# A change to a kernel

A Trainium2 kernel in raw Bass. Each change is traced through the code before it is run; then its result is given, and at the end why.

## The inputs

From the reference program:

~~~python
D_MODEL = 1024
BATCH = 1
SEQ = 256
DEPTH = 1
DEC_BATCH = 8
DEC_SEQ = 16
PAST_LEN = 512
CHUNK = 64
Q_BLOCK = 128
TOK_BLOCK = 128
EPS = 1e-6
H_A = 8
KVH_A = 2
GRP_A = H_A // KVH_A
DH_A = 64
H_IDX = 8
D_IDX = 64
TOPK_MAX = 256
H_B = 4
DK_B = 64
DV_B = 128
ROT_BASE = 10000.0
W_A = H_A * DH_A
W_B = H_B * DV_B
D_MIX = W_A + W_B
SPLIT_SIZES = (H_A * DH_A, KVH_A * DH_A, KVH_A * DH_A, H_IDX * D_IDX, D_IDX, H_IDX,
               H_B * DK_B, H_B * DK_B, H_B * DV_B, W_B)
D_IN = H_A * DH_A + 2 * KVH_A * DH_A + H_IDX * D_IDX + D_IDX + H_IDX + 2 * H_B * DK_B + H_B * DV_B + W_B
N_KEYS = 128
N_EXPERTS = N_KEYS * N_KEYS
PEER_HEADS = 8
PEER_TOPK = 16
D_PKEY = 256
D_PHALF = D_PKEY // 2
kernel_name = 'hybrid_dsa_retention_peer_stream_step'
_drawn_inputs = setup_inputs
def setup_inputs(seed: int = 0) -> dict:
    key = jax.random.key(seed)
    ks = jax.random.split(key, 16)
    def nrm(k, shape, s):
        return jax.random.normal(k, shape, jnp.float32) * s
    return {
        'x_prompt': nrm(ks[0], (BATCH, SEQ, D_MODEL), 1.0),
        'x_sample': nrm(ks[1], (DEC_BATCH, DEC_SEQ, D_MODEL), 1.0),
        'cache_attn_k': nrm(ks[2], (DEPTH, DEC_BATCH, PAST_LEN, KVH_A, DH_A), 1.0),
        'cache_attn_v': nrm(ks[3], (DEPTH, DEC_BATCH, PAST_LEN, KVH_A, DH_A), 1.0),
        'cache_idx_k': nrm(ks[4], (DEPTH, DEC_BATCH, PAST_LEN, D_IDX), 1.0),
        'state_retention': nrm(ks[5], (DEPTH, DEC_BATCH, H_B, DK_B, DV_B), 0.5),
        'ln1_g': 1.0 + nrm(ks[6], (DEPTH, D_MODEL), 0.02),
        'w_in': nrm(ks[7], (DEPTH, D_MODEL, D_IN), D_MODEL ** -0.5),
        'w_out': nrm(ks[8], (DEPTH, D_MIX, D_MODEL), D_MIX ** -0.5),
        'ln2_g': 1.0 + nrm(ks[9], (DEPTH, D_MODEL), 0.02),
        'peer_w_query': nrm(ks[10], (DEPTH, D_MODEL, PEER_HEADS * D_PKEY), D_MODEL ** -0.5),
        'peer_keys1': nrm(ks[11], (DEPTH, N_KEYS, D_PHALF), D_PHALF ** -0.5),
        'peer_keys2': nrm(ks[12], (DEPTH, N_KEYS, D_PHALF), D_PHALF ** -0.5),
        'peer_u': nrm(ks[13], (DEPTH, N_EXPERTS, D_MODEL), D_MODEL ** -0.5),
        'peer_v': nrm(ks[14], (DEPTH, N_EXPERTS, D_MODEL), PEER_HEADS ** -0.5),
        'ln_final_g': 1.0 + nrm(ks[15], (D_MODEL,), 0.02),
    }
def setup_inputs(seed=0):
    import zlib
    import numpy as np
    out = dict(_drawn_inputs(seed))
    spreads = {}
    factors = {}
    for name, (base, spread) in spreads.items():
        noise = np.random.default_rng([zlib.crc32(name.encode()), seed]).standard_normal(out[name].shape)
        drawn = base * np.exp(spread * noise) if base else spread * noise
        out[name] = jnp.asarray(drawn.astype(out[name].dtype))
    for name, factor in factors.items():
        out[name] = (out[name] * factor).astype(out[name].dtype)
    return out
~~~

## The kernel

This version passes the check below. Parts that the changes do not touch are left out, as marked.

~~~python
from contextlib import ExitStack
import numpy as np
import concourse.bass as bass
from concourse import mybir
F32 = mybir.dt.float32
BF16 = mybir.dt.bfloat16
U32 = mybir.dt.uint32
ALU = mybir.AluOpType
ACT = mybir.ActivationFunctionType
AX = mybir.AxisListType
P = 128
D = 1024
KC = D // P
TILES = 3
NTOK = TILES * P
STREAMS, STEPS, PAST = 8, 16, 512
HA, KVH, GRP, DH = 8, 2, 4, 64
HI = 8
HB, DK, DV = 4, 64, 128
CHUNK = 64
TOPK = (64, 64, 132)
KEYS = (128, 256, 640)
NKV = 2 * P + DH + HI
HP, KP, NK = 8, 16, 128
UNITS = TILES * HP
G = 8
GROUPS = KP // G
EPS = 1e-6
TAKEN = -3.39e38
BARRED = -3.0e38
OFF = -1.0e30
LG = [float(np.log(np.float32(1.0) - np.float32(2.0) ** np.float32(-5.0 - h))) for h in range(HB)]
# ... lines 33 to 51 left out
    half = (t // STEPS % 2)[None, :] == (t[:, None] // DK)
# ... lines 53 to 63 left out
def build(nc, a, o):
    with ExitStack() as ctx:
        def sb(name, shape, dt=F32):
            return ctx.enter_context(nc.sbuf_tensor(name, shape, dt))
        def sem(name):
            return ctx.enter_context(nc.semaphore(name))
# ... lines 70 to 97 left out
        ps = ctx.enter_context(nc.psum_tensor("ps", [P, 8, 512], F32))
        psf = ps[:, :, :].rearrange("p b n -> p (b n)")
        rowf = rows[:, :, :].rearrange("p g n -> p (g n)")
        wtf = wt[:, :, :].rearrange("p s n -> p (s n)")
        SLOT = KC * 512
        def at(region, off, n):
            return region[:, off:off + n]
# ... lines 105 to 125 left out
        WZ = 8 * 144
# ... lines 127 to 133 left out
        mixT = at(wtf, 2 * SLOT, KC * NTOK).rearrange("p (c t) -> p c t", c=KC)
        am1 = at(wtf, 2 * SLOT + 3072, 512).rearrange("p (h i) -> p h i", h=HB)
        am2 = at(wtf, 2 * SLOT + 3584, 512).rearrange("p (h i) -> p h i", h=HB)
        prod = at(wtf, 3 * SLOT, 1024).rearrange("p (e i q h d) -> p e i q h d", e=2, i=2, q=2, h=HB)
        s0 = at(wtf, 3 * SLOT, 2048).rearrange("p (q h v) -> p q h v", q=4, h=HB)
        prob = at(wtf, 3 * SLOT + 2048, 1280).rearrange("p (b n) -> p b n", b=2)
        selb = at(wtf, 3 * SLOT + 3328, 512).bitcast(BF16).rearrange("p (b k t) -> p b k t", b=STREAMS, k=8)
        snp = at(wtf, 3 * SLOT + 3840, 256).rearrange("p (q v) -> p q v", q=2)
        probT = at(wtf, 4 * SLOT + 2048, 1280).rearrange("p (b n) -> p b n", b=2)
        dmask_s = at(wtf, 3 * SLOT + 2048, 512)
        kz = at(wtf, 4 * SLOT + 2048, 2048).rearrange("p (q h e d) -> p q h e d", q=4, h=HB, e=2)
        ckv = [at(wtf, 4 * SLOT + b % 7 * 1024, 1024) if b in (0, 1, 7) else
               at(rowf, 12288 + (b - 2) * 1024, 1024) if b < 5 else at(rowf, (b - 5) * 1024, 1024)
               for b in range(STREAMS)]
        PLACE = (2, 3, 4, 0, 1, 5, 6, 7)
        row = [rows[:, place, :] for place in PLACE]
        diag = dmask[:, :, :].rearrange("p h (i n) -> p (h i) n", n=P)
        gfb = at(wtf, 2048, D)
        rot = at(work, 3072, TILES * 512).rearrange("p (t h e d) -> p t h e d", t=TILES, h=2 * HB, e=2)
        h2 = (at(work, 0, D), at(wtf, 1024, D))
        h2T = at(work, 1024, D).rearrange("p (c t) -> p c t", c=KC)
        qT = at(work, 2048, 512).rearrange("p (b e t) -> p b e t", b=2, e=2)
        rest = (at(work, 2560, P), at(work, 4480, P))
        cand = at(work, 2688, 256)
        cand2 = at(work, 2944, 256)
        hot = at(work, 3200, 512).rearrange("p (e k r) -> p e k r", e=2, k=KP)
        hoti = at(work, 3712, 512).rearrange("p (e k r) -> p e k r", e=2, k=KP)
        top = at(work, 4224, 32).rearrange("p (e k) -> p e k", e=2)
        topi = at(work, 4256, 32).bitcast(U32).rearrange("p (e k) -> p e k", e=2)
        topf = at(work, 4288, 32).rearrange("p (e k) -> p e k", e=2)
        best = at(work, 4320, KP)
        besti = at(work, 4336, KP).bitcast(U32)
        rank = at(work, 4352, 32).bitcast(U32).rearrange("p (e k) -> p e k", e=2)
        rankf = at(work, 4384, 32).rearrange("p (e k) -> p e k", e=2)
        half_id = at(work, 4416, 32).rearrange("p (e k) -> p e k", e=2)
        ebest = at(work, 4448, 2 * KP).rearrange("p (b k) -> p b k", b=2)
        NAMES = ["kv", "qi", "qa", "vb", "gb", "qkb", "out0", "out1", "q0", "q1", "q2", "q3"]
        w_in = {n: sem("w_" + n) for n in NAMES}
# ... lines 172 to 177 left out
        sqd, msd, rsd, hready, x1_done = (sem(n) for n in ("squares", "mean_square", "rstd", "h_ready", "x1_done"))
        ht_ps, ht_act, ht_dve = sem("ht_ps"), sem("ht_act"), sem("ht_dve")
# ... lines 180 to 190 left out
        wout, h2t_ps, h2t_act, h2t_dve = sem("wout"), sem("h2t_ps"), sem("h2t_act"), sem("h2t_dve")
        q_ps, q_sb, sc2_ps, topped, best_set, gexp, picked = (sem(n) for n in (
            "q_ps", "q_sb", "sc2_ps", "topped", "best_set", "gexp", "picked"))
        staged, seen, dotted, gelued, diagd, acc, y_init, y_read, y_out = (sem(n) for n in (
            "staged", "seen", "dotted", "gelued", "diagd", "acc", "y_init", "y_read", "y_out"))
        landed = [sem(f"landed{s}") for s in range(G)]
        chain = sem("dve_chain")
        slot_of = {"kv": 0, "qi": 1, "qa": 2, "vb": 3, "gb": 4, "qkb": 5, "out0": 0, "out1": 1,
                   "q0": 5, "q1": 3, "q2": 4, "q3": 2}
        width = {"kv": NKV}
        def wv(name):
            w = width.get(name, 512)
            return wt[:, slot_of[name], 0:KC * w].rearrange("p (c n) -> p c n", c=KC)
        def load_w(eng, name):
            w = width.get(name, 512)
            eng.dma_start(wt[:, slot_of[name], 0:KC * w], a["w_" + name]).then_inc(w_in[name], 16)
        UN = ([("kv", "n", t) for t in range(TILES)] + [("qi", "t", j) for j in range(4)]
              + [("qa", "t", g) for g in range(GRP)] + [("vb", "n", t) for t in range(TILES)]
              + [("qkb", "n", t) for t in range(TILES)] + [("gb", "n", t) for t in range(TILES)])
        QKB = 14
        def taken(n):
            if QKB <= n < QKB + TILES:
                return proj_dve, n - QKB + 1
            return proj_act, n + 1 - (TILES if n > QKB else 0)
        PROMPT_ATT = 2 * GRP
        ATT = [(t, g) for t in range(2) for g in range(GRP)] + [(2, b) for b in range(STREAMS)]
        def q_psum(u):
            return ps[:, 2 + u % 2, 0:256] if u else ps[:, 7, 0:256]
        def sc_psum(u):
            return ps[:, 4 + u % 2, 0:256] if u else ps[:, 7, 256:512]
        PROMPT_AFTER = {11: (0,), 12: (1,), 13: (2,), 14: (3, 4), 15: (5, 6), 16: (7,)}
        block = ctx.enter_context(nc.Block())
        @block.sync
        def _(sp):
            sp.dma_start(x[:, 0, :], a["x"][0]).then_inc(x_in[0], 16)
            sp.dma_start(g1b, a["ln1_g"].partition_broadcast(P)).then_inc(g1_in, 16)
            sp.dma_start(ident[:], a["ident"]).then_inc(ident_in, 16)
            sp.dma_start(half4[:], a["half"]).then_inc(ident_in, 16)
            for t in (1, 2):
                sp.dma_start(x[:, t, :], a["x"][t]).then_inc(x_in[t], 16)
            load_w(sp, "kv")
            load_w(sp, "qi")
            for name, dst in (("e8", e8[:]), ("m16", m16[:]), ("iota", iota[:]), ("kd", kd[:]),
# ... lines 234 to 250 left out
            sp.wait_ge(biased, 3)
            sp.wait_ge(pv_ps, PROMPT_ATT)
            load_w(sp, "out0")
            load_w(sp, "out1")
            sp.wait_ge(proj_act, 3)
            for t in range(TILES):
                for k, (c0, c1) in enumerate(((0, P), (P, 2 * P), (2 * P, 2 * P + DH))):
                    sp.dma_start(o["kv"][t][k], kvnat[:, t, c0:c1]).then_inc(out_done, 16)
            sp.wait_ge(sp_sb, 2)
            sp.dma_start(o["state_p"], snp).then_inc(out_done, 16)
            sp.wait_ge(ss_sb, HB)
            for e in range(2):
                sp.dma_start(o["state_s"][e], s0[64 * e:64 * e + 64, :, :, :]).then_inc(out_done, 16)
            sp.wait_ge(out_done, 16 * 12)
            sp.wait_ge(pv_sb, 2 * len(ATT))
            load_w(sp, "q1")
            load_w(sp, "q2")
            sp.wait_ge(wout, TILES)
            load_w(sp, "q3")
            sp.dma_start(gfb, a["ln_final_g"].partition_broadcast(P)).then_inc(gf_in, 16)
            for t in range(TILES):
                sp.wait_ge(y_out, t + 1)
                sp.dma_start(o["y"][t], x[:, t, :]).then_inc(out_done, 16)
            sp.wait_ge(out_done, 16 * 15)
        @block.gpsimd
        def _(pool):
            def take_rstd(n):
                pool.wait_ge(msd, n + 1)
                pool.tensor_tensor(rstd[:, n:n + 1], ms[:, n:n + 1], half4[:, 0:1], ALU.pow).then_inc(rsd, 1)
# ... lines 280 to 282 left out
            pool.wait_ge(proj, 3)
            pool.memset(at(wtf, 0, TILES * WZ), 0.0).then_inc(wz_zero, 1)
            pool.wait_ge(proj, 7)
            for b in range(STREAMS):
# ... lines 287 to 304 left out
            for b in range(2, STREAMS - 1):
                load_ckv(b)
            pool.wait_ge(pv_ps, PROMPT_ATT + 1)
            load_ckv(STREAMS - 1)
            def gathers(par, g, unit, first=False):
                pool.wait_ge(picked, unit + 1)
                if not first:
                    pool.sem_inc(seen)
                pool.tensor_copy(stage[:, par, :], ids[:, bass.ds(g * G, G)]).then_inc(staged, 1)
                for s in range(G):
                    if s == 0:
                        pool.wait_ge(staged, g + 1)
                        if first:
                            pool.wait_ge(mt_ps, TILES)
                            pool.wait_ge(qzb_set, 2)
                    if s == 3 and first:
                        pool.wait_ge(pv_ps, len(ATT))
                    if s == 7 and first:
                        pool.wait_ge(out_done, 16 * 12)
                    if not first:
                        pool.wait_ge(acc, (g - 1) * G + s + 1)
                    pool.sem_inc(seen)
                    pool.indirect_dma_start(row[s], None, a["uv"], bass.IndirectOffsetOnAxis(
                        ap=stage[:, par, s:s + 1], axis=0)).then_inc(landed[s], 16)
            def span(g0, g1):
                pairs = (g1 - g0) // 2
                with pool.Fori(0, pairs) as i:
                    gathers(1, i * 2 + g0, i + (g0 - 1) // 2)
                    gathers(0, i * 2 + (g0 + 1), i + (g0 + 1) // 2)
                if (g1 - g0) % 2:
                    gathers(1, g1 - 1, (g1 - 1) // 2)
            per_tile = HP * GROUPS
            gathers(0, 0, 0, first=True)
            span(1, 7)
            take_rstd(TILES + 1)
            take_rstd(TILES + 2)
            span(7, per_tile + 5)
            take_rstd(2 * TILES)
            span(per_tile + 5, 2 * per_tile + 5)
            take_rstd(2 * TILES + 1)
            span(2 * per_tile + 5, 3 * per_tile)
            take_rstd(2 * TILES + 2)
        @block.tensor
        def _(pe):
            def mm(out, lhsT, rhs, start=True, stop=True):
                return nc.tensor.matmul(out, lhsT, rhs, start=start, stop=stop)
            def tr(out, in_, k=P):
                return nc.tensor.transpose(out, in_, ident[0:k, 0:k])
            pe.wait_ge(ident_in, 32)
            for t in range(TILES):
                pe.wait_ge(hready, t + 1)
                if t == 2:
                    pe.wait_ge(ht_act, 1)
                    pe.wait_ge(ht_dve, 1)
                for c in range(KC):
                    last = tr(ps[:, 2 * (t % 2) + c // 4, (c % 4) * P:(c % 4 + 1) * P], hnat[:, t % 2, c * P:(c + 1) * P])
                last.then_inc(ht_ps, 1)
            def unit(n):
                name, kind, i = UN[n]
                if i == 0:
                    pe.wait_ge(w_in[name], 16)
                if n == 0:
                    pe.wait_ge(ht_act, TILES)
                    pe.wait_ge(ht_dve, TILES)
                if n >= 2:
                    pe.wait_ge(*taken(n - 2))
                w, bank = wv(name), 6 + n % 2
                for c in range(KC):
                    if kind == "n":
                        last = mm(ps[:, bank, 0:width.get(name, 512)], hT[:, c, i * P:(i + 1) * P], w[:, c, :],
                                  c == 0, c == KC - 1)
                    else:
                        last = mm(ps[:, bank, 0:NTOK], w[:, c, i * P:(i + 1) * P], hT[:, c, :], c == 0, c == KC - 1)
                last.then_inc(proj, 1)
            for n in range(3):
# ... lines 380 to 426 left out
            def att_scores(n):
                t, i = ATT[n]
                b = 2 * (n % 2)
                if n == 0:
                    pe.wait_ge(relued, 24)
                if n == PROMPT_ATT:
                    pe.wait_ge(mt_sb, TILES)
                    pe.wait_ge(sp_sb, 2)
                    pe.wait_ge(sel_set, 1)
                    pe.wait_ge(qzb_set, 2)
                if t < 2:
                    pe.wait_ge(proj_act, 7 + i + 1)
                if i == 0:
                    pe.wait_ge(biased, t + 1)
                if n % PROMPT_ATT >= 2:
                    pe.wait_ge(expd, n - 1)
                if t < 2:
                    for k in range(KVH):
                        r = slice(64 * k, 64 * k + 64)
                        out = ps[:, b + k, 0:KEYS[t]]
                        mm(out, qaT[r, i, t * P:(t + 1) * P], kaT[r, 0:KEYS[t]], True, False)
                        last = mm(out, ident_bf[:], bias[t], False, True)
                else:
                    pe.wait_ge(ckv_in[i], 32)
                    lhs = qzb[:, i, :, :, :]
                    mm(ps[:, b, :], lhs, ckv[i][:, 0:PAST], True, False)
                    mm(ps[:, b, :], selb[:, i, :, :], bias[2][:, 0:512], False, True)
                    mm(ps[:, b + 1, 0:P], lhs, kaT[:, 2 * P:3 * P], True, False)
                    last = mm(ps[:, b + 1, 0:P], selb[:, i, :, :], bias[2][:, 512:640], False, True)
                last.then_inc(sc_ps, 1)
            def att_out(n):
                t, i = ATT[n]
                pe.wait_ge(pscaled, n + 1)
                if n == 0:
                    pe.wait_ge(scored, 3)
                if n == PROMPT_ATT:
                    pe.wait_ge(h2t_act, 1)
                    pe.wait_ge(h2t_dve, 1)
                if n >= 1:
                    pe.wait_ge(pt_sb, n)
                if t < 2:
                    for c in range(t + 1):
                        for k in range(KVH):
                            last = tr(ps[:, 4, c * 256 + k * P:c * 256 + (k + 1) * P],
                                      prob_p[:, n % 2, k * 256 + c * P:k * 256 + (c + 1) * P])
                else:
                    for c in range(5):
                        last = tr(psf[:, 4 * 512 + c * P:4 * 512 + (c + 1) * P], prob[:, n % 2, c * P:(c + 1) * P])
                last.then_inc(pt_ps, 1)
                if n % PROMPT_ATT + 2 < PROMPT_ATT:
                    att_scores(n + 2)
                pe.wait_ge(pt_sb, n + 1)
                if n >= 1:
                    pe.wait_ge(pv_sb, 2 * n)
                if t < 2:
                    for c in range(t + 1):
                        last = mm(ps[:, 5, 0:256], kvnat[:, c, P:2 * P], probT_p[:, n % 2, c * 256:(c + 1) * 256], c == 0, c == t)
                else:
                    for c in range(5):
                        lhs = ckv[i][:, PAST + c * P:PAST + (c + 1) * P] if c < 4 else kvnat[:, 2, P:2 * P]
                        last = mm(ps[:, 6, 0:P], lhs, probT[:, n % 2, c * P:(c + 1) * P], c == 0, c == 4)
                last.then_inc(pv_ps, 1)
            for n in range(7, QKB + TILES):
# ... lines 490 to 492 left out
                for m in PROMPT_AFTER.get(n, ()):
                    att_out(m)
            pe.wait_ge(expd, PROMPT_ATT)
            for t in range(2):
                pe.wait_ge(proj_dve, t + 1)
# ... lines 498 to 508 left out
            pe.wait_ge(rt_sb, 2)
            pe.wait_ge(pt_sb, PROMPT_ATT)
            pe.wait_ge(pv_sb, 2 * PROMPT_ATT)
            for h in range(HB):
                r = slice(64 * (h % 2), 64 * (h % 2) + 64)
# ... lines 514 to 528 left out
            def retained_1():
                pe.wait_ge(s_masked, 3)
                for h in range(HB):
                    mm(ps[:, 1, h * P:(h + 1) * P], am0[:, h, P:2 * P], vb[:, 0, h * P:(h + 1) * P], True, False)
                    last = mm(ps[:, 1, h * P:(h + 1) * P], am1[:, h, :], vb[:, 1, h * P:(h + 1) * P], False, True)
                last.then_inc(o_ps, 1)
            def states_s():
                pe.wait_ge(kdec, 4)
                pe.wait_ge(s_masked, 4)
                pe.wait_ge(*taken(len(UN) - 1))
                for q in range(4):
                    for h in range(HB):
                        last = mm(ps[:, 4 + q, h * P:(h + 1) * P], kz[:, q, h, :, :], vb[:, 2, h * P:(h + 1) * P])
                last.then_inc(ss_ps, 1)
            def retained_2():
                pe.wait_ge(x1_done, 1)
                pe.wait_ge(qz_set, HB)
                pe.wait_ge(s0_in, 32)
                for h in range(HB):
                    mm(ps[:, 2, h * P:(h + 1) * P], am2[:, h, :], vb[:, 2, h * P:(h + 1) * P], True, False)
                    for q in range(4):
                        last = mm(ps[:, 2, h * P:(h + 1) * P], qz[:, h, q * P:(q + 1) * P], s0[:, q, h, :], False, q == 3)
                last.then_inc(o_ps, 1)
            def state_p():
                for q in range(2):
                    for t in range(2):
                        last = mm(ps[:, 3, q * 256:(q + 1) * 256], kdn[:, t, 2 * q:2 * q + 2, :],
                                  vb[:, t, q * 256:(q + 1) * 256], t == 0, t == 1)
                last.then_inc(sp_ps, 1)
            def mix_t(t):
                pe.wait_ge(o_norm, t + 1)
                for c in range(4):
                    last = tr(ps[:, t, c * P:(c + 1) * P], mixnat[:, t, c * P:(c + 1) * P])
                last.then_inc(mt_ps, 1)
            def out_proj(t, bank):
                if t == 0:
                    pe.wait_ge(w_in["out0"], 16)
                    pe.wait_ge(w_in["out1"], 16)
                    pe.wait_ge(mt_sb, 1)
                if t == 2:
                    pe.wait_ge(x1_done, 2)
                for e in range(2):
                    w = wv(f"out{e}")
                    for c in range(KC):
                        last = mm(ps[:, bank + e, :], mixT[:, c, t * P:(t + 1) * P], w[:, c, :], c == 0, c == KC - 1)
                last.then_inc(wout, 1)
            def h2_t(t, bank):
                pe.wait_ge(hready, TILES + t + 1)
                if t == 0:
                    pe.wait_ge(ss_sb, HB)
                else:
                    pe.wait_ge(x1_done, TILES)
                    pe.wait_ge(h2t_act, t)
                    pe.wait_ge(h2t_dve, t)
                for c in range(KC):
                    last = tr(ps[:, bank + c // 4, (c % 4) * P:(c % 4 + 1) * P], h2[t % 2][:, c * P:(c + 1) * P])
                last.then_inc(h2t_ps, 1)
            def query(u):
                t, h = divmod(u, HP)
                if h == 0:
                    pe.wait_ge(h2t_act, t + 1)
                    pe.wait_ge(h2t_dve, t + 1)
                if t == 0 and h % 2 == 0:
                    pe.wait_ge(w_in[f"q{h // 2}"], 16)
                w = wv(f"q{h // 2}")
                for e in range(2):
                    col = (h % 2) * 256 + e * P
                    for c in range(KC):
                        last = mm(q_psum(u)[:, e * P:(e + 1) * P], w[:, c, col:col + P], h2T[:, c, :], c == 0, c == KC - 1)
                last.then_inc(q_ps, 1)
            def query_scores(u):
                if u >= 2:
                    pe.wait_ge(topped, u - 1)
                pe.wait_ge(q_sb, u + 1)
                for e in range(2):
                    last = mm(sc_psum(u)[:, e * P:(e + 1) * P], qT[:, u % 2, e, :], keysT[:, e, :])
                last.then_inc(sc2_ps, 1)
            def y_start(t):
                if t > 0:
                    pe.wait_ge(y_read, t)
                else:
                    pe.wait_ge(topped, 1)
                pe.wait_ge(x1_done, t + 1)
                for e in range(2):
                    last = mm(ps[:, 6 + e, :], ident[:], x[:, t, e * 512:(e + 1) * 512], True, False)
                last.then_inc(y_init, 1)
            def add_expert(n, s, stop=False):
                pe.wait_ge(diagd, n + 1)
                for e in range(2):
                    last = mm(ps[:, 6 + e, :], diag[:, s, :], row[s][:, D + e * 512:D + (e + 1) * 512], False, stop)
                last.then_inc(acc, 1)
                return last
            def picks(u):
                final = u % HP == HP - 1
                if final:
                    for s in range(G):
                        add_expert(u * KP + s, s)
                    for s in range(G):
                        add_expert(u * KP + G + s, s, s == G - 1)
                else:
                    with pe.Fori(0, GROUPS) as i:
                        for s in range(G):
                            add_expert(i * G + (u * KP + s), s)
            mix_t(0)
            out_proj(0, 2)
            retained_1()
            retained_2()
            states_s()
            state_p()
            h2_t(0, 4)
            pe.wait_ge(keys_in, 32)
            query(0)
            query_scores(0)
            mix_t(1)
            mix_t(2)
            att_scores(PROMPT_ATT)
            att_scores(PROMPT_ATT + 1)
            for n in range(PROMPT_ATT, len(ATT)):
                att_out(n)
            pe.wait_ge(expd, len(ATT))
            pe.wait_ge(pv_sb, 2 * len(ATT))
            for u in (1, 2):
                query(u)
                query_scores(u)
            for u in range(UNITS):
                t, h = divmod(u, HP)
                if h == 0:
                    y_start(t)
                picks(u)
                if u + 3 < UNITS:
                    query(u + 3)
                    query_scores(u + 3)
                if u + 1 < TILES:
                    out_proj(u + 1, 0)
                if h == HP - 4 and t + 1 < TILES:
                    h2_t(t + 1, 0)
        @block.scalar
        def _(act):
            def A(*args, **kw):
                return nc.scalar.activation(*args, **kw)
            def copy(out, in_):
                return A(out, in_, ACT.Copy)
            def take_hT(t):
                act.wait_ge(ht_ps, t + 1)
                copy(hT[:, 0:4, t * P:(t + 1) * P], ps[:, 2 * (t % 2), :].rearrange("p (c t) -> p c t", c=4)).then_inc(ht_act, 1)
            for t in range(TILES):
                act.wait_ge(x_in[t], 16)
                if t == 2:
                    act.wait_ge(ht_ps, 1)
                A(hnat[:, t % 2, :], x[:, t, :], ACT.Square, accum_out=sumsq[:, t:t + 1]).then_inc(sqd, 1)
                if t >= 1:
                    take_hT(t - 1)
            take_hT(2)
            def take(n):
                name, kind, i = UN[n]
                act.wait_ge(proj, n + 1)
                src = ps[:, 6 + n % 2, :]
                if name == "kv":
# ... lines 687 to 700 left out
            for m in range(24):
                t, g = divmod(m, 8)
                act.wait_ge(dots, m + 1)
                if m >= 2:
                    act.wait_ge(combined, m - 1)
                k = KEYS[t]
                A(relu[:, m % 2, 0:k], psf[:, 1024 * (m % 2):1024 * (m % 2) + k], ACT.Relu).then_inc(relued, 1)
            def att_exp(n):
                t, i = ATT[n]
                act.wait_ge(smax, n + 1)
                if n == 0:
                    act.wait_ge(combined, 24)
                if n >= 2:
                    act.wait_ge(pt_ps, n - 1)
                c = n % 2
                if t < 2:
                    for k in range(KVH):
                        ins = A(prob_p[:, c, k * 256:k * 256 + KEYS[t]], ps[:, 2 * c + k, 0:KEYS[t]], ACT.Exp,
                                bias=negmax[:, c, k:k + 1], scale=DH ** -0.5, accum_out=esum[:, c, k:k + 1])
                else:
                    ins = A(prob[:, c, :], psf[:, 1024 * c:1024 * c + 640], ACT.Exp,
                            bias=negmax[:, c, 0:1], scale=DH ** -0.5, accum_out=esum[:, c, 0:1])
                ins.then_inc(expd, 1)
            def att_take(n):
                t, i = ATT[n]
                c = n % 2
                act.wait_ge(pt_ps, n + 1)
                if n >= 2:
                    act.wait_ge(pv_ps, n - 1)
                if t < 2:
                    k = 256 * (t + 1)
                    copy(probT_p[:, c, 0:k], ps[:, 4, 0:k]).then_inc(pt_sb, 1)
                else:
                    copy(probT[:, c, :], psf[:, 2048:2048 + 640]).then_inc(pt_sb, 1)
                if n % PROMPT_ATT + 2 < PROMPT_ATT:
                    att_exp(n + 2)
                act.wait_ge(pv_ps, n + 1)
                for k in range(KVH):
                    r = slice(64 * k, 64 * k + 64)
                    if t < 2:
                        copy(mixT[r, i, t * P:(t + 1) * P], ps[r, 5, k * P:(k + 1) * P]).then_inc(pv_sb, 1)
                    else:
                        copy(mixT[r, 0:GRP, 2 * P + i * STEPS:2 * P + (i + 1) * STEPS],
                             ps[r, 6, k * 64:(k + 1) * 64].rearrange("p (g t) -> p g t", g=GRP)).then_inc(pv_sb, 1)
# ... lines 745 to 751 left out
            for t in range(2):
                act.wait_ge(rt_ps, t + 1)
                copy(rT[:, t, :, :], ps[:, t, :].rearrange("p (s t) -> p s t", s=4)).then_inc(rt_sb, 1)
            take(QKB + TILES)
            act.wait_ge(rt_ps, 3)
            copy(qTd, ps[:, 2, :].rearrange("p (h t) -> p h t", h=HB)).then_inc(rt_sb, 1)
            act.wait_ge(rt_ps, 4)
            copy(kTs, ps[:, 3, 0:256].rearrange("p (s t) -> p s t", s=2)).then_inc(rt_sb, 1)
            take(QKB + TILES + 1)
            take(QKB + TILES + 2)
            def square(n, src, scratch):
                A(scratch, src, ACT.Square, accum_out=sumsq[:, n:n + 1]).then_inc(sqd, 1)
            def h2_take(t, bank):
                act.wait_ge(h2t_ps, t + 1)
                copy(h2T[:, 0:4, :], ps[:, bank, :].rearrange("p (c t) -> p c t", c=4)).then_inc(h2t_act, 1)
            def take_q(u):
                act.wait_ge(q_ps, u + 1)
                if u >= 2:
                    act.wait_ge(sc2_ps, u - 1)
                copy(qT[:, u % 2, :, :], q_psum(u).rearrange("p (e t) -> p e t", e=2)).then_inc(q_sb, 1)
            def gate_exp(u):
                act.wait_ge(best_set, u + 1)
                A(ebest[:, u % 2, :], best, ACT.Exp, bias=negbest[:], accum_out=gsum[:, u % 2:u % 2 + 1]).then_inc(gexp, 1)
            def gelus(u):
                with act.Fori(0, GROUPS) as i:
                    for s in range(G):
                        act.wait_ge(dotted, i * G + (u * KP + s + 1))
                        A(zact[:, s:s + 1], zdot[:, s:s + 1], ACT.Gelu).then_inc(gelued, 1)
            def mix_take(t):
                act.wait_ge(mt_ps, t + 1)
                copy(mixT[:, 4:8, t * P:(t + 1) * P], ps[:, t, :].rearrange("p (c t) -> p c t", c=4)).then_inc(mt_sb, 1)
            mix_take(0)
            act.wait_ge(x1_done, 1)
            square(TILES, x[:, 0, :], h2[0])
            act.wait_ge(sp_ps, 1)
            for e in range(2):
                copy(snp[64 * e:64 * e + 64, :, :], ps[64 * e:64 * e + 64, 3, :].rearrange(
                    "p (q e v) -> p q e v", q=2, e=2)[:, :, e, :]).then_inc(sp_sb, 1)
            h2_take(0, 4)
            take_q(0)
            mix_take(1)
            mix_take(2)
            att_exp(PROMPT_ATT)
            att_exp(PROMPT_ATT + 1)
            for n in range(PROMPT_ATT, len(ATT)):
                att_take(n)
                if n == PROMPT_ATT + 2:
                    gate_exp(0)
            take_q(1)
            take_q(2)
            gate_exp(1)
            for u in range(UNITS):
                t, h = divmod(u, HP)
                gelus(u)
                if h == HP - 1:
                    act.wait_ge(y_read, t + 1)
                    square(2 * TILES + t, x[:, t, :], h2[t % 2])
                if u + 2 < UNITS:
                    gate_exp(u + 2)
                if u + 3 < UNITS:
                    take_q(u + 3)
                if u == 2:
                    act.wait_ge(x1_done, TILES)
                    square(TILES + 1, x[:, 1, :], h2[1])
                    act.wait_ge(msd, TILES + 2)
                    square(TILES + 2, x[:, 2, :], h2[1])
                if h == HP - 4 and t + 1 < TILES:
                    h2_take(t + 1, 0)
        @block.vector
        def _(dve):
            V = nc.vector
            count = {}
            def then(ins, s=chain):
                key = s.name
                count[key] = count.get(key, 0) + 1
                ins.then_inc(s, 1)
                dve.wait_ge(s, count[key])
            def mean_square(n):
                dve.wait_ge(sqd, n + 1)
                then(V.tensor_scalar(ms[:, n:n + 1], sumsq[:, n:n + 1], 1.0 / D, EPS, ALU.mult, ALU.add), msd)
            def normed(out, n, t, gain, s):
                dve.wait_ge(rsd, n + 1)
                then(V.scalar_tensor_tensor(out, x[:, t, :], rstd[:, n:n + 1], gain, ALU.mult, ALU.mult), s)
# ... lines 835 to 870 left out
            def att_scale(n):
                t, i = ATT[n]
                c = n % 2
                w = 2 if t < 2 else 1
                dve.wait_ge(expd, n + 1)
                then(V.reciprocal(resum[:, 0:w], esum[:, c, 0:w]))
                if t < 2:
                    then(V.tensor_scalar(prob_p[:, c, 0:KEYS[t]], prob_p[:, c, 0:KEYS[t]], resum[:, 0:1], None, ALU.mult))
                    then(V.tensor_scalar(prob_p[:, c, 256:256 + KEYS[t]], prob_p[:, c, 256:256 + KEYS[t]], resum[:, 1:2], None, ALU.mult), pscaled)
                else:
                    then(V.tensor_scalar(prob[:, c, :], prob[:, c, :], resum[:, 0:1], None, ALU.mult), pscaled)
            def att_step(n):
                if n % PROMPT_ATT + 1 < PROMPT_ATT:
                    att_scale(n + 1)
                if n % PROMPT_ATT + 2 < PROMPT_ATT:
                    att_max(n + 2)
# ... lines 887 to 977 left out
            for k in range(KVH):
                r = slice(64 * k, 64 * k + 64)
                then(V.tensor_copy(qzb[r, :, k, :, :], qaT[r, :, 2 * P:3 * P].rearrange("p g (b t) -> p b g t", b=STREAMS)), qzb_set)
            def carry_states():
                dve.wait_ge(ss_ps, 1)
                dve.wait_ge(o_ps, TILES)
                for h in range(HB):
                    then(V.scalar_tensor_tensor(s0[:, :, h, :], s0[:, :, h, :], float(np.exp(STEPS * LG[h])),
                                                ps[:, 4:8, h * P:(h + 1) * P], ALU.mult, ALU.add), ss_sb)
            def add_mix(t, bank):
                dve.wait_ge(wout, t + 1)
                then(V.tensor_tensor(x[:, t, :], psf[:, bank * 512:(bank + 2) * 512], x[:, t, :], ALU.add), x1_done)
            def h2_take(t, bank):
                dve.wait_ge(h2t_ps, t + 1)
                then(V.tensor_copy(h2T[:, 4:8, :], ps[:, bank + 1, :].rearrange("p (c t) -> p c t", c=4)), h2t_dve)
            def top16_halves(u):
                dve.wait_ge(sc2_ps, u + 1)
                s = [sc_psum(u)[:, e * P:(e + 1) * P] for e in range(2)]
                for e in range(2):
                    ins = V.max(out=top[:, e, 0:8], in_=s[e])
                then(ins)
                for e in range(2):
                    ins = V.match_replace(out=rest[e], in_to_replace=top[:, e, 0:8], in_values=s[e], imm_value=TAKEN)
                then(ins)
                for e in range(2):
                    ins = V.max(out=top[:, e, 8:16], in_=rest[e])
                for e in range(2):
                    ins = V.max_index(topi[:, e, 0:8], top[:, e, 0:8], s[e])
                then(ins, topped)
                for e in range(2):
                    ins = V.max_index(topi[:, e, 8:16], top[:, e, 8:16], rest[e])
                then(ins)
                then(V.tensor_copy(topf, topi))
            def top16_pairs(u):
                c4 = cand.rearrange("p (i j) -> p i j", i=KP)
                then(V.tensor_tensor(c4, top[:, 0, :].rearrange("p (i a) -> p i a", a=1).broadcast_to([P, KP, KP]),
                                     top[:, 1:2, :].broadcast_to([P, KP, KP]), ALU.add))
                if u >= 1:
                    dve.wait_ge(gexp, u)
                then(V.max(out=best[:, 0:8], in_=cand))
                then(V.match_replace(out=cand2, in_to_replace=best[:, 0:8], in_values=cand, imm_value=TAKEN))
                then(V.max(out=best[:, 8:16], in_=cand2))
                then(V.tensor_scalar(negbest[:], best[:, 0:1], -1.0, None, ALU.mult), best_set)
                V.max_index(besti[:, 0:8], best[:, 0:8], cand)
                then(V.max_index(besti[:, 8:16], best[:, 8:16], cand2))
            def top16_ids(u):
                V.tensor_scalar(rank[:, 0, :], besti, 4, None, ALU.logical_shift_right)
                then(V.tensor_scalar(rank[:, 1, :], besti, 15, None, ALU.bitwise_and))
                then(V.tensor_copy(rankf, rank))
                for e in range(2):
                    ins = (V.tensor_tensor(hot[:, e, :, :], rankf[:, e, :].rearrange("p (k a) -> p k a", a=1).broadcast_to([P, KP, KP]),
                                         iota[:].rearrange("p (a r) -> p a r", a=1).broadcast_to([P, KP, KP]), ALU.is_equal))
                then(ins)
                for e in range(2):
                    ins = (V.tensor_tensor(hoti[:, e, :, :], hot[:, e, :, :], topf[:, e:e + 1, :].broadcast_to([P, KP, KP]), ALU.mult))
                then(ins)
                then(V.tensor_reduce(half_id, hoti, AX.X, ALU.add))
                dve.wait_ge(gexp, u + 1)
                then(V.reciprocal(rgsum[:], gsum[:, u % 2:u % 2 + 1]))
                then(V.tensor_scalar(gates[:, u * KP:(u + 1) * KP], ebest[:, u % 2, :], rgsum[:], None, ALU.mult))
                then(V.scalar_tensor_tensor(ids[:, u * KP:(u + 1) * KP], half_id[:, 0, :], float(NK), half_id[:, 1, :],
                                            ALU.mult, ALU.add), picked)
            def top16(u):
                top16_halves(u)
                top16_pairs(u)
                top16_ids(u)
            def picks(u):
                t = u // HP
                def scaled(n, s):
                    dve.wait_ge(gelued, n + 1)
                    V.tensor_scalar(diag[:, s, :], ident[:], zact[:, s:s + 1], gates[:, bass.ds(n, 1)],
                                    ALU.mult, ALU.mult).then_inc(diagd, 1)
                with dve.Fori(0, GROUPS) as i:
                    for s in range(G):
                        dve.wait_ge(landed[s], (i + (u * GROUPS + 1)) * 16)
                        V.tensor_tensor_reduce(row[s][:, 0:D], row[s][:, 0:D], h2[t % 2], 1.0, 0.0, ALU.mult, ALU.add,
                                               zdot[:, s:s + 1]).then_inc(dotted, 1)
                        if s > 0:
                            scaled(i * G + (u * KP + s - 1), s - 1)
                    scaled(i * G + (u * KP + G - 1), G - 1)
            add_mix(0, 2)
            dve.wait_ge(keys_in, 32)
            mean_square(TILES)
            normed(h2[0], TILES, 0, g2b[:], hready)
            group_norm(1)
            carry_states()
            h2_take(0, 4)
            group_norm(2)
            top16_halves(0)
            att_max(PROMPT_ATT)
            att_max(PROMPT_ATT + 1)
            att_scale(PROMPT_ATT)
            for n in range(PROMPT_ATT, len(ATT)):
                att_step(n)
                if n == PROMPT_ATT + 1:
                    top16_pairs(0)
                if n == PROMPT_ATT + 3:
                    top16_ids(0)
            top16(1)
            for u in range(UNITS):
                t, h = divmod(u, HP)
                picks(u)
                if h == HP - 1:
                    dve.wait_ge(acc, (u + 1) * KP)
                    then(V.tensor_copy(x[:, t, :], psf[:, 6 * 512:8 * 512]), y_read)
                if u in (1, 2):
                    add_mix(u, 0)
                if u + 2 < UNITS:
                    top16(u + 2)
                if u == 2:
                    mean_square(TILES + 1)
                    mean_square(TILES + 2)
                if h == HP - 5 and t + 1 < TILES:
                    normed(h2[(t + 1) % 2], TILES + t + 1, t + 1, g2b[:], hready)
                if h == 2 and t > 0:
                    dve.wait_ge(gf_in, 16)
                    normed(x[:, t - 1, :], 2 * TILES + t - 1, t - 1, gfb, y_out)
                if h == HP - 1:
                    mean_square(2 * TILES + t)
                if h == HP - 4 and t + 1 < TILES:
                    h2_take(t + 1, 0)
            normed(x[:, TILES - 1, :], 3 * TILES - 1, TILES - 1, gfb, y_out)
def kernel(x_prompt, x_sample, cache_attn_k, cache_attn_v, cache_idx_k, state_retention, ln1_g, w_in, w_out, ln2_g,
# ... lines 1101 to 1103 left out
    def chunked(w):
        return w.reshape(KC, P, -1).transpose(1, 0, 2).reshape(P, -1)
    w, wo, wq = (np.asarray(v)[0] for v in (w_in, w_out, peer_w_query))
    c_qa, c_kv, c_qi = 0, HA * DH, HA * DH + 2 * KVH * DH
# ... lines 1108 to 1134 left out
    ins = {k: nc.dram_tensor(f"in_{k}", v.shape, mybir.dt.from_np(v.dtype), kind="ExternalInput").ap()
# ... lines 1136 to 1138 left out
    outs = {k: nc.dram_tensor(f"out_{k}", s, F32, kind="ExternalOutput").ap() for k, s in shapes.items()}
# ... lines 1140 to 1151 left out
~~~

## The check

Each version is built for the chip and then run in the instruction-level simulator with its race detector on. The run must end, and the outputs must be finite and agree with the reference within bounds. A version can fail by a data race, a semaphore race, a deadlock, NaN or inf, wrong values, a read of memory that it has not written, or a refusal by the build. The simulator fills memory that was never written with NaN and refuses most reads of bytes that still belong to an earlier tile.

## Change 1, to the kernel above

~~~diff
--- before.py
+++ after.py
@@ -149,6 +149,7 @@
         row = [rows[:, place, :] for place in PLACE]
         diag = dmask[:, :, :].rearrange("p h (i n) -> p (h i) n", n=P)
         gfb = at(wtf, 2048, D)
+        sq = at(wtf, 3072, D)
         rot = at(work, 3072, TILES * 512).rearrange("p (t h e d) -> p t h e d", t=TILES, h=2 * HB, e=2)
         h2 = (at(work, 0, D), at(wtf, 1024, D))
         h2T = at(work, 1024, D).rearrange("p (c t) -> p c t", c=KC)
@@ -214,10 +215,12 @@
             return proj_act, n + 1 - (TILES if n > QKB else 0)
         PROMPT_ATT = 2 * GRP
         ATT = [(t, g) for t in range(2) for g in range(GRP)] + [(2, b) for b in range(STREAMS)]
+        EARLY = 2
         def q_psum(u):
-            return ps[:, 2 + u % 2, 0:256] if u else ps[:, 7, 0:256]
+            return ps[:, 2 + u % 2, 0:256] if u >= EARLY else ps[:, 7, 0:256]
         def sc_psum(u):
-            return ps[:, 4 + u % 2, 0:256] if u else ps[:, 7, 256:512]
+            return ps[:, 4 + u % 2, 0:256] if u >= EARLY else ps[:, 7, 256:512]
+        LATER_OUT = {0: ((1, 0),), 1: ((1, 1), (2, 0)), 2: ((2, 1),)}
         PROMPT_AFTER = {11: (0,), 12: (1,), 13: (2,), 14: (3, 4), 15: (5, 6), 16: (7,)}
         block = ctx.enter_context(nc.Block())
         @block.sync
@@ -265,7 +268,7 @@
             sp.wait_ge(pv_sb, 2 * len(ATT))
             load_w(sp, "q1")
             load_w(sp, "q2")
-            sp.wait_ge(wout, TILES)
+            sp.wait_ge(wout, 2 * TILES)
             load_w(sp, "q3")
             sp.dma_start(gfb, a["ln_final_g"].partition_broadcast(P)).then_inc(gf_in, 16)
             for t in range(TILES):
@@ -337,8 +340,8 @@
             gathers(0, 0, 0, first=True)
             span(1, 7)
             take_rstd(TILES + 1)
+            span(7, per_tile + 5)
             take_rstd(TILES + 2)
-            span(7, per_tile + 5)
             take_rstd(2 * TILES)
             span(per_tile + 5, 2 * per_tile + 5)
             take_rstd(2 * TILES + 1)
@@ -363,9 +366,9 @@
                 name, kind, i = UN[n]
                 if i == 0:
                     pe.wait_ge(w_in[name], 16)
-                if n == 0:
-                    pe.wait_ge(ht_act, TILES)
-                    pe.wait_ge(ht_dve, TILES)
+                if name == "kv":
+                    pe.wait_ge(ht_act, i + 1)
+                    pe.wait_ge(ht_dve, i + 1)
                 if n >= 2:
                     pe.wait_ge(*taken(n - 2))
                 w, bank = wv(name), 6 + n % 2
@@ -541,7 +544,7 @@
                         last = mm(ps[:, 4 + q, h * P:(h + 1) * P], kz[:, q, h, :, :], vb[:, 2, h * P:(h + 1) * P])
                 last.then_inc(ss_ps, 1)
             def retained_2():
-                pe.wait_ge(x1_done, 1)
+                pe.wait_ge(x1_done, 2)
                 pe.wait_ge(qz_set, HB)
                 pe.wait_ge(s0_in, 32)
                 for h in range(HB):
@@ -560,24 +563,23 @@
                 for c in range(4):
                     last = tr(ps[:, t, c * P:(c + 1) * P], mixnat[:, t, c * P:(c + 1) * P])
                 last.then_inc(mt_ps, 1)
-            def out_proj(t, bank):
-                if t == 0:
+            def out_proj(t, bank, e):
+                if t == 0 and e == 0:
                     pe.wait_ge(w_in["out0"], 16)
                     pe.wait_ge(w_in["out1"], 16)
                     pe.wait_ge(mt_sb, 1)
                 if t == 2:
-                    pe.wait_ge(x1_done, 2)
-                for e in range(2):
-                    w = wv(f"out{e}")
-                    for c in range(KC):
-                        last = mm(ps[:, bank + e, :], mixT[:, c, t * P:(t + 1) * P], w[:, c, :], c == 0, c == KC - 1)
+                    pe.wait_ge(x1_done, 2 + e + 1)
+                w = wv(f"out{e}")
+                for c in range(KC):
+                    last = mm(ps[:, bank + e, :], mixT[:, c, t * P:(t + 1) * P], w[:, c, :], c == 0, c == KC - 1)
                 last.then_inc(wout, 1)
             def h2_t(t, bank):
                 pe.wait_ge(hready, TILES + t + 1)
                 if t == 0:
                     pe.wait_ge(ss_sb, HB)
                 else:
-                    pe.wait_ge(x1_done, TILES)
+                    pe.wait_ge(x1_done, 2 * TILES)
                     pe.wait_ge(h2t_act, t)
                     pe.wait_ge(h2t_dve, t)
                 for c in range(KC):
@@ -590,6 +592,8 @@
                     pe.wait_ge(h2t_dve, t + 1)
                 if t == 0 and h % 2 == 0:
                     pe.wait_ge(w_in[f"q{h // 2}"], 16)
+                if u == 1:
+                    pe.wait_ge(topped, 1)
                 w = wv(f"q{h // 2}")
                 for e in range(2):
                     col = (h % 2) * 256 + e * P
@@ -606,9 +610,10 @@
             def y_start(t):
                 if t > 0:
                     pe.wait_ge(y_read, t)
-                else:
-                    pe.wait_ge(topped, 1)
-                pe.wait_ge(x1_done, t + 1)
+                    pe.wait_ge(sqd, 2 * TILES + t)
+                else:
+                    pe.wait_ge(topped, EARLY)
+                pe.wait_ge(x1_done, 2 * t + 2)
                 for e in range(2):
                     last = mm(ps[:, 6 + e, :], ident[:], x[:, t, e * 512:(e + 1) * 512], True, False)
                 last.then_inc(y_init, 1)
@@ -630,7 +635,8 @@
                         for s in range(G):
                             add_expert(i * G + (u * KP + s), s)
             mix_t(0)
-            out_proj(0, 2)
+            out_proj(0, 2, 0)
+            out_proj(0, 2, 1)
             retained_1()
             retained_2()
             states_s()
@@ -645,21 +651,25 @@
             att_scores(PROMPT_ATT + 1)
             for n in range(PROMPT_ATT, len(ATT)):
                 att_out(n)
+                if n == PROMPT_ATT + 1:
+                    query(1)
+                if n == PROMPT_ATT + 2:
+                    query_scores(1)
             pe.wait_ge(expd, len(ATT))
             pe.wait_ge(pv_sb, 2 * len(ATT))
-            for u in (1, 2):
-                query(u)
-                query_scores(u)
             for u in range(UNITS):
                 t, h = divmod(u, HP)
                 if h == 0:
                     y_start(t)
                 picks(u)
+                if u == 0:
+                    query(2)
+                    query_scores(2)
                 if u + 3 < UNITS:
                     query(u + 3)
                     query_scores(u + 3)
-                if u + 1 < TILES:
-                    out_proj(u + 1, 0)
+                for tile, e in LATER_OUT.get(u, ()):
+                    out_proj(tile, 0, e)
                 if h == HP - 4 and t + 1 < TILES:
                     h2_t(t + 1, 0)
         @block.scalar
@@ -781,7 +791,7 @@
                 act.wait_ge(mt_ps, t + 1)
                 copy(mixT[:, 4:8, t * P:(t + 1) * P], ps[:, t, :].rearrange("p (c t) -> p c t", c=4)).then_inc(mt_sb, 1)
             mix_take(0)
-            act.wait_ge(x1_done, 1)
+            act.wait_ge(x1_done, 2)
             square(TILES, x[:, 0, :], h2[0])
             act.wait_ge(sp_ps, 1)
             for e in range(2):
@@ -795,26 +805,31 @@
             att_exp(PROMPT_ATT + 1)
             for n in range(PROMPT_ATT, len(ATT)):
                 att_take(n)
-                if n == PROMPT_ATT + 2:
+                if n == PROMPT_ATT:
                     gate_exp(0)
-            take_q(1)
-            take_q(2)
-            gate_exp(1)
+                if n == PROMPT_ATT + 1:
+                    take_q(1)
+                if n == PROMPT_ATT + 5:
+                    gate_exp(1)
             for u in range(UNITS):
                 t, h = divmod(u, HP)
                 gelus(u)
                 if h == HP - 1:
-                    act.wait_ge(y_read, t + 1)
-                    square(2 * TILES + t, x[:, t, :], h2[t % 2])
+                    act.wait_ge(acc, (u + 1) * KP)
+                    square(2 * TILES + t, psf[:, 6 * 512:8 * 512], h2[t % 2])
+                if u == 0:
+                    take_q(2)
                 if u + 2 < UNITS:
                     gate_exp(u + 2)
                 if u + 3 < UNITS:
                     take_q(u + 3)
                 if u == 2:
-                    act.wait_ge(x1_done, TILES)
+                    act.wait_ge(x1_done, 5)
                     square(TILES + 1, x[:, 1, :], h2[1])
+                if u == 3:
+                    act.wait_ge(x1_done, 2 * TILES)
                     act.wait_ge(msd, TILES + 2)
-                    square(TILES + 2, x[:, 2, :], h2[1])
+                    square(TILES + 2, x[:, 2, :], sq)
                 if h == HP - 4 and t + 1 < TILES:
                     h2_take(t + 1, 0)
         @block.vector
@@ -984,9 +999,10 @@
                 for h in range(HB):
                     then(V.scalar_tensor_tensor(s0[:, :, h, :], s0[:, :, h, :], float(np.exp(STEPS * LG[h])),
                                                 ps[:, 4:8, h * P:(h + 1) * P], ALU.mult, ALU.add), ss_sb)
-            def add_mix(t, bank):
-                dve.wait_ge(wout, t + 1)
-                then(V.tensor_tensor(x[:, t, :], psf[:, bank * 512:(bank + 2) * 512], x[:, t, :], ALU.add), x1_done)
+            def add_mix(t, bank, e):
+                dve.wait_ge(wout, 2 * t + e + 1)
+                half = x[:, t, e * 512:(e + 1) * 512]
+                then(V.tensor_tensor(half, ps[:, bank + e, :], half, ALU.add), x1_done)
             def h2_take(t, bank):
                 dve.wait_ge(h2t_ps, t + 1)
                 then(V.tensor_copy(h2T[:, 4:8, :], ps[:, bank + 1, :].rearrange("p (c t) -> p c t", c=4)), h2t_dve)
@@ -1055,7 +1071,8 @@
                         if s > 0:
                             scaled(i * G + (u * KP + s - 1), s - 1)
                     scaled(i * G + (u * KP + G - 1), G - 1)
-            add_mix(0, 2)
+            add_mix(0, 2, 0)
+            add_mix(0, 2, 1)
             dve.wait_ge(keys_in, 32)
             mean_square(TILES)
             normed(h2[0], TILES, 0, g2b[:], hready)
@@ -1069,23 +1086,29 @@
             att_scale(PROMPT_ATT)
             for n in range(PROMPT_ATT, len(ATT)):
                 att_step(n)
+                if n == PROMPT_ATT:
+                    top16_pairs(0)
                 if n == PROMPT_ATT + 1:
-                    top16_pairs(0)
+                    top16_ids(0)
                 if n == PROMPT_ATT + 3:
-                    top16_ids(0)
-            top16(1)
+                    top16_halves(1)
+                if n == PROMPT_ATT + 4:
+                    top16_pairs(1)
+                if n == PROMPT_ATT + 6:
+                    top16_ids(1)
             for u in range(UNITS):
                 t, h = divmod(u, HP)
                 picks(u)
                 if h == HP - 1:
                     dve.wait_ge(acc, (u + 1) * KP)
                     then(V.tensor_copy(x[:, t, :], psf[:, 6 * 512:8 * 512]), y_read)
-                if u in (1, 2):
-                    add_mix(u, 0)
+                for tile, e in LATER_OUT.get(u - 1, ()):
+                    add_mix(tile, 0, e)
                 if u + 2 < UNITS:
                     top16(u + 2)
                 if u == 2:
                     mean_square(TILES + 1)
+                if u == 3:
                     mean_square(TILES + 2)
                 if h == HP - 5 and t + 1 < TILES:
                     normed(h2[(t + 1) % 2], TILES + t + 1, t + 1, g2b[:], hready)
~~~

### Trace

1. The diff in order:
- `sq` is new at wtf 3072..4095. `EARLY = 2` puts q/sc of units 0 and 1 in bank 7. `LATER_OUT` lists half projections.
- sp waits `wout` 6. Pool moves `take_rstd(TILES + 2)` past `span(7, ...)`.
- The kv units wait `ht_act`/`ht_dve` i+1. `retained_2` waits `x1_done` 2.
- `out_proj` and `add_mix` work per half e. `h2_t` waits `x1_done` 6. `query(1)` waits `topped` 1.
- `y_start` waits `sqd` or `topped` 2, and `x1_done` 2t+2.
- PE, ACT and DVE move unit 1 of the search into the sample attention, and PE moves unit 2 after `picks(0)`, ACT after `gelus(0)`.
- The ACT final square reads PSUM banks 6 and 7 after `acc`. The tile 2 square goes to `sq` at u=3. `mean_square(TILES + 2)` moves to u=3.

2. kv waits. Unit i reads only `hT[:, c, i * P:(i + 1) * P]`, and i=2 still waits for 3 before any "t" unit reads all columns. ACT's `take_hT` increments in tile order. DVE's half is left out, so its order is not shown. Banks 6 and 7 are outside the transposes' 0..3.

3. Half projections. PE issues (0,0),(0,1),(1,0),(1,1),(2,0),(2,1), so `wout` runs 1..6, and `2 * t + e + 1` names the same order. DVE adds (1,0) at u=1, (1,1) and (2,0) at u=2, (2,1) at u=3, giving `x1_done` 3, 4, 5, 6. `out_proj(2,0,0)` overwrites bank 0 after 3, and `out_proj(2,0,1)` overwrites bank 1 after 4. Those are exactly the reads of tile 1's halves. For tile 0, half 1 goes to bank 3 while DVE may read bank 2, so the banks differ. `retained_2` and then `state_p` reuse banks 2 and 3 after `x1_done` 2.

4. Is `h2[1]` (wtf 1024..2047), inside slot 0, scratched while out0 is still being read? The square waits `x1_done` 5. That needs `wout` 5, so `out_proj(2, 0, 0)`, the last reader of out0, has finished. The remaining half reads slot 1. `sq` is written after 6, and gfb occupies 2048..3071, disjoint from it. q3 in slot 2 waits `wout` 6, after the last mixT read.

5. Unit 1 in bank 7. Sample attention uses banks 0..3 for scores, 4 and 5 for transposes and 6 for output. `query(1)` waits `topped` 1, put on the last PSUM read of `top16_halves(0)`. That read follows `sc2_ps` 1, itself after `q_sb` 1, so ACT has left bank 7 too. `query_scores(1)` waits `q_sb` 2. DVE reads bank 7 only after `sc2_ps` 2. Weight q0 was waited for at u=0. Other aliases of qT's second half in `work` may stand in left-out lines.

6. Could the new interleaving block?
- ACT runs take 8, gate 0, take 9, q 1, then takes 10..13 and gate 1. DVE runs step 8, pairs 0, step 9, ids 0, steps 10 and 11, halves 1, step 12, pairs 1, steps 13 and 14, ids 1.
- gate 0 needs `best_set` 1, which depends only on step 8. Step 8 needs `expd` 10, issued before the loop, and scores 10, which are issued inside `att_out(8)`.
- take_q(1) needs `q_ps` 2, issued right after `att_out(9)`. PE `att_out(10)` needs take 10, which follows take_q(1), and `q_ps` is already given.
- gate 1 needs pairs 1, after step 12. ids 1 needs gate 1, which follows take 13. Take 13 needs `smax` 16 from step 13, before ids 1. No cycle appears.
- `top16_pairs(1)` waits `gexp` 1 before overwriting `best`.

7. Unit 2. PE issues query 2 after picks 0. ACT takes it after gelus 0, before `gate_exp(2)`. DVE's `top16(2)` then gets `sc2_ps` 3. Query 3 uses bank 3 and scores 3 use bank 5. ACT reaches take_q(3) after gate 2, which needs only `best_set` 3. This chain closes.

8. rstd counts. Squares run 4 at u=2, 5 at u=3, 6 at u=7. Pool after group 6 waits `msd` 5, given by DVE at u=2 from groups up to 5. DVE's `normed` at u=3 waits `rsd` 5, given there. Index 5 is taken after group 20; its `msd` 6 came at u=3. Index 6 waits `msd` 7 from u=7. At u=10 DVE needs groups 20 and 21 and then `rsd` 7; Pool supplies them without needing unit 10. Index 5 is used at u=11, when `rsd` is already 7.

9. Does the final square meet another access? Before, ACT had `act.wait_ge(y_read, t + 1)` and read SBUF x. Now it has `act.wait_ge(acc, (u + 1) * KP)` and reads `psf[:, 6 * 512:8 * 512]`. DVE runs `dve.wait_ge(acc, (u + 1) * KP)` and then `V.tensor_copy(x[:, t, :], psf[:, 6 * 512:8 * 512])`. At u=7 both wait `acc` 128, at u=15 256, at u=23 384. ACT's last gelu and DVE's last diag both precede the final matmuls, so the same increment normally releases both engines. Both then traverse banks 6 and 7 on all 128 partitions.

10. Is anything between them? The removed `y_read` wait was the order. The new `pe.wait_ge(sqd, 2 * TILES + t)` and `y_read` protect only against PE's next write: `sqd` 7 for t=1 and 8 for t=2 are right. DVE meets `sqd` only in `mean_square(2 * TILES + t)`, after its copy. Neither read waits for the other. The Trainium skill's PSUM page says ScalarE and VectorE reads of one bank and quadrant at once raise `PSUM_COLLISION` and return wrong data, reads against reads included. Equal values in memory therefore do not make the pair safe.

11. Do other ACT and DVE pairs share a bank? `h2_take` splits `bank` and `bank + 1`. Bank 7 in step 5 is ordered by `q_sb`, `sc2_ps` and `topped`. The scratch `h2[t % 2]` is free once `acc` implies every dot of the unit. Only the final read is exposed.

12. Weighing. Counts, slots, weights and deadlock chains close as far as printed lines go. One fault stands: two engines read banks 6 and 7 with no order, first at u=7, released by the same count. The remaining doubt is whether the check treats a read against a read as a conflict; if not, the version would likely pass. The forecast is a PSUM bank conflict between ACT's square and DVE's copy.

Verdict before the run: it fails with a data race (chance of passing: 42 in 100).

### Result

The version failed with a data race.

~~~text
PsumBankConflict: PSUM bank conflict (core 0): Activation READ(ps) and the earlier DVE READ(ps) both use PSUM bank 6, partitions 0-31, and nothing orders them: the earlier instruction is DVE instruction #902 and engine Activation is only synchronized with DVE instructions through #901.
Prior Instruction I-6591 : DVE TensorCopy wait:S[acc]>=128 out=[dt.float32@x_set:[[3072, 128], [1, 1024]]] in=[dt.float32@ps_set+3072:[[4096, 128], [1, 1024]]]  update:S[y_read]++1
Current Instruction I-4066 : ACT Activation wait:S[acc]>=128 out=[dt.float32@work_set:[[4608, 128], [1, 1024]], dt.float32@sumsq_set+6:[[9, 128], [1, 1]]] in=[dt.float32@ps_set+3072:[[4096, 128], [1, 1024]], 0, 1, 0] func=ActivationFunctionType.Square  update:S[squares]++1
~~~

## Trying a fix

Steps 9 and 10 found it: I-6591, DVE #902, is the `y_read` copy; I-4066 is ACT's square. Both wait `acc` 128 and read bank 6; ACT knows DVE only through #901. The square must wait for `y_read`; `mix_take` and `take_q` reads are already ordered.

~~~diff
--- before.py
+++ after.py
@@ -816,5 +816,5 @@
                 gelus(u)
                 if h == HP - 1:
-                    act.wait_ge(acc, (u + 1) * KP)
+                    act.wait_ge(y_read, t + 1)
                     square(2 * TILES + t, psf[:, 6 * 512:8 * 512], h2[t % 2])
                 if u == 0:
~~~

`y_read` is raised by the copy's completion, itself after `acc` 128, 256 or 384, so the square follows both the final matmuls and the copy. PE still waits `sqd` 7 or 8 before rewriting the banks. DVE copies before any wait that needs this square or the next `gexp`, so no cycle arises. The residual risk is a hidden fault after u=7, for instance in the moved rstd counts; the printed counts close. Chance of passing: 90 in 100.

The patched version passed the check.

The run confirms that `act.wait_ge(y_read, t + 1)` cures the fault in the simulator; it was not run on a chip. The square still reads PSUM but no longer overlaps DVE's copy: the release straight from `acc` is given up. The same order could be had the other way round, with DVE's copy waiting for `sqd` 7, 8 and 9. That "`mix_take` and `take_q` reads are already ordered" rests for `mix_take` partly on left-out lines.

## Why change 1 failed

The deciding rule stands in the Trainium skill's PSUM page: two engines may not access one bank and quadrant together, reads against reads included. That page reports wrong read data and error status 1004 on trn2. With one release for both engines an overlap on the chip is likely (not run), so a chip would probably be harmed too. Before the change ACT waited for the copy and then read x in SBUF, so it never touched these banks here.

The trace in hindsight. The forecast named the right fault. Steps 9 and 10 decided it, and they hold. Step 8 is false in one clause: Pool does need unit 10 for group 21, whose gathers wait `acc` 161 to 168, the first eight picks of that unit. `rsd` 7 comes before those gathers in Pool's order and needs no `acc` count of unit 10, so the slip hides no deadlock. The result settles the doubt in step 12: the checker does treat a read against a read as a bank conflict. The patched version keeps the split projections and moved searches, and the simulator reported no fault in them. Steps 2 and 5 left DVE's part of hT and the aliases in `work` to left-out lines.

To carry over. When a change moves one engine's read from an SBUF copy back to the PSUM source, check that it is ordered against every access by another engine, the copying engine's own read included, to the same bank and quadrant, since two reads by ScalarE and VectorE conflict as well, whichever columns they touch.
